# A change to a kernel

A Trainium2 kernel in raw Bass. Each change is traced through the code before it is run; then its result is given, and at the end why.

## The inputs

From the reference program:

~~~python
D_MODEL = 1024
BATCH = 1
SEQ = 256
DEPTH = 1
PLE_DIM = 256
D_CONF = D_MODEL // 2
D_SC = D_MODEL // 2
N_GROUPS_CONF = 8
N_GROUPS_SC = 8
CONF_KERNEL = 31
SC_KERNEL = 3
FFN_KERNEL = 3
D_FF = 2816
EPS = 1e-6
W_IN_COLS = 2 * D_CONF + 3 * D_SC + 2 * D_MODEL
HEAD_DIM = 64
SWA_Q_HEADS = 8
SWA_KV_HEADS = 2
SWA_GROUP = SWA_Q_HEADS // SWA_KV_HEADS
WINDOW = 128
DIFF_HEADS = 4
DIFF_V_DIM = 2 * HEAD_DIM
SWA_WIDTH = SWA_Q_HEADS * HEAD_DIM
DIFF_WIDTH = DIFF_HEADS * DIFF_V_DIM
MIX_WIDTH = SWA_WIDTH + DIFF_WIDTH
QA_COLS = SWA_Q_HEADS * HEAD_DIM
KA_COLS = SWA_KV_HEADS * HEAD_DIM
VA_COLS = SWA_KV_HEADS * HEAD_DIM
QB_COLS = DIFF_HEADS * 2 * HEAD_DIM
KB_COLS = DIFF_HEADS * 2 * HEAD_DIM
VB_COLS = DIFF_HEADS * DIFF_V_DIM
IN_COLS = QA_COLS + KA_COLS + VA_COLS + QB_COLS + KB_COLS + VB_COLS
Q_BLOCK = 128
D_FF_2 = 4 * D_MODEL
CONV_WIDTH = 3
_drawn_inputs = setup_inputs
def setup_inputs(seed=0):
    out = dict(first_inputs(seed))
    for name, value in second_inputs(seed + 1).items():
        if name != "x":
            out[name + "_2"] = value
    return out
def setup_inputs(seed=0):
    import zlib
    import numpy as np
    out = dict(_drawn_inputs(seed))
    spreads = {}
    factors = {'b_gate': 8.0,
     'ln_a_b': 4.768,
     'conv_f_b': 4.076,
     'g_ple': 5.335,
     'diff_lq1_2': 6.161,
     'diff_lk1_2': 5.218,
     'conv_b_2': 3.421,
     'diff_lq2_2': 64.0,
     'diff_lk2_2': 64.0}
    for name, (base, spread) in spreads.items():
        noise = np.random.default_rng([zlib.crc32(name.encode()), seed]).standard_normal(out[name].shape)
        drawn = base * np.exp(spread * noise) if base else spread * noise
        out[name] = __import__('jax').numpy.asarray(drawn.astype(out[name].dtype))
    for name, factor in factors.items():
        out[name] = (out[name] * factor).astype(out[name].dtype)
    return out
~~~

## The kernel

This version passes the check below. Parts that the changes do not touch are left out, as marked.

~~~python
import math
from contextlib import ExitStack
import numpy as np
import concourse.bass as bass
from concourse import mybir
P = 128
TOK = 256
D = 1024
DC = D // P
D_CONF = D_SC = 512
CK = D_CONF // P
TAPS_A, TAPS_B, TAPS_F = 31, 3, 3
# ... lines 13 to 33 left out
RING = 4
SQ_RING = 6
LEAD = 3
# ... lines 37 to 89 left out
for _step in STEPS:
    _tiles = [IN2_TILES[_step["unit"]]] if _step["unit"] is not None else []
    _y_tiles = [("y", _c) for _c in _step["y_chunks"][:1] if _c < LATE_Y]
    _v_tiles = [("v_T", _step["v_trans"])] if _step["v_trans"] is not None else []
# ... lines 94 to 97 left out
CHUNK0 = {}
_n = 0
for _name, _chunks in [("h_in", DC), ("s", CK), ("a", CK), ("mix", DC), ("f", FC), ("y", DC), ("f2", FC2)]:
    CHUNK0[_name] = _n
# ... lines 102 to 108 stand in the diff
SQ, ADD = {}, {}
for _name in NORMS:
    for _c in range(CK if _name == "ln" else DC):
        for _key in [("final", _c), ("final_g", _c)] if _name == "final" else [(_name, _c)]:
            SQ[_key] = len(SQ) + 1
            if _name != "up2" and 0 < _c < (CK if _name == "ln" else DC) - (_name not in ALL_ADDED):
                ADD[_key] = len(ADD) + 1
SQ_SRC0 = {"up": 0, "gate": DC, "final": 2 * DC, "up2": 3 * DC}
SCALES = {"in": 1, "up": 2, "gate": 3, "final": 4, "up2": 5}
SCALED0 = {"in": 0, "up": IN_DEFERRED, "gate": IN_DEFERRED + 2 * FC,
           "up2": IN_DEFERRED + 2 * FC + DC}
TAP0 = {"up": 0, "up2": FC}
# ... lines 121 to 130 stand in the diff
    if u < UNIT0["b_out"]:
        return 4 <= u and (u % 2 == 1 or u % RING == 0 and u > IN_DEFERRED)
    if u < UNIT0["up"]:
        return u % 2 == 1 and u not in (UNIT0["ple"] + 1, UNIT0["ple"] + 3)
    if UNIT0["gate"] + LEAD <= u < UNIT0["in2"] or u == UNIT0["down"] + LEAD:
        return False
    return u % RING == 3 and u != UNIT0["up"] + LEAD
VEC_COLS = [("g_mix", DC), ("b_gate", 2 * DC), ("conv_a_w", CK * TAPS_A), ("conv_a_b", CK),
            ("ln_a_g", CK), ("ln_a_b", CK), ("conv_b_w", CK * TAPS_B), ("g_ffn", DC),
# ... lines 140 to 157 left out
MAPS = [("swa", h, 0) for h in SWA_ORDER] + [("diff", h, m) for h in range(4) for m in range(2)]
# ... lines 159 to 183 left out
        r[t] = ("src_ready", CHUNK0["y"] + tile[1] + (2 if tile[1] < 4 else 1)) if tile[0] == "y" else \
# ... lines 185 to 187 left out
def build(nc, d):
# ... lines 189 to 191 left out
    with ExitStack() as ctx:
# ... lines 193 to 228 left out
        h_hi = sb("h_hi", [P, DC, TOK], f32r)
# ... lines 230 to 244 left out
        last_sq = sb("last_sq", [P, 2, TOK])
        scales = sb("scales", [P, 2, TOK])
        ev = [sb(f"ev{i}", [P, TOK]) for i in range(4)]
# ... lines 248 to 266 left out
        cv_pad = place("cv_pad", [P, CK, TOK + TAPS_B - 1])
# ... lines 268 to 285 left out
        row_sum = place("row_sum", [P, 16, 2])
        rden = place("rden", [P, 16, 2])
        y_ss = place("y_ss", [P, 5, 2])
        y_ms, y_rstd = place("y_ms", [P, 5, 2]), place("y_rstd", [P, 5, 2])
        bank = [ctx.enter_context(nc.psum_tensor(f"bank{i}", [P, 512], f32)) for i in range(8)]
        stat, rbc = bank[4], bank[5]
        a_pad = [bank[6], bank[7], bank[4], bank[5]]
        late_y = [bank[6], bank[7]]
        score_ps, probT_ps, pv_ps = [bank[6], bank[7]], bank[4], bank[5]
        def y_tile(c):
            if c >= LATE_Y:
                return late_y[(c - LATE_Y) % 2][:, 0:TOK]
            half = c % 2 if c < 4 else 0
            return bank[IN2_TILE["y", c - half] % RING][:, half * TOK:(half + 1) * TOK]
        def vcol(name, i):
# ... lines 301 to 308 stand in the diff
            return slice(HALF * half, HALF * half + HALF)
        def block_cols(m):
            if m < N_SWA:
                return ((0, P + 1), (PIECE, 3 * PIECE - 2))
# ... lines 313 to 318 left out
        vec_in, const_in, p_in = sem("vec_in"), sem("const_in"), sem("p_in")
        raw_in = [sem(f"raw_in{i}") for i in range(RING)]
        hi_ready = sem("hi_ready")
        lo_ready = [sem(f"lo_ready{i}") for i in range(RING)]
        unit_done = sem("unit_done")
        src_ready = sem("src_ready")
        op_hi, op_lo = sem("op_hi"), sem("op_lo")
        p_hi_ready, p_lo_ready = sem("p_hi_ready"), sem("p_lo_ready")
        sq_src = sem("sq_src")
        sq_ready = sem("sq_ready")
# ... lines 329 to 331 left out
        ms_ready = sem("ms_ready")
        ms_step = sem("ms_step")
        pow_step = sem("pow_step")
        scales_ready = sem("scales_ready")
# ... lines 336 to 338 left out
        scaled = sem("scaled")
        gg_ready = sem("gg_ready")
        rstd_ready = sem("rstd_ready")
# ... lines 342 to 345 left out
        sig_ready = sem("sig_ready")
        pad_ready = sem("pad_ready")
# ... lines 348 to 357 left out
        taps_done = sem("taps_done")
        gelu_ready = sem("gelu_ready")
        res_step = sem("res_step")
        pg_ready = sem("pg_ready")
        copied = sem("copied")
# ... lines 363 to 383 left out
        def slot(u):
            return u % RING
# ... lines 386 to 397 left out
        def _(sp):
            def load(name, i, wait, col=0):
                s, n = wait
                if n is not None:
                    sp.wait_ge(lo_ready[s], n)
# ... lines 403 to 417 left out
            sp.dma_start(vec[:], d["vec"]).then_inc(vec_in, 16)
# ... lines 419 to 422 left out
            for name, units, _ in PHASES:
# ... lines 424 to 435 left out
                if name == "gate":
                    sp.wait_ge(unit_done, UNIT0["gate"])
                    sp.dma_start(dist[:], d["dist"].rearrange("p (c t) -> p c t", c=2)
                                 ).then_inc(dist_in, 16)
                if name == "up2":
                    sp.wait_ge(unit_done, UNIT0["up2"])
                    sp.dma_start(post_gain[:], d["post_gain"].partition_broadcast(P)
                                 ).then_inc(post_gain_in, 16)
            for n in range(4):
                b, half = divmod(n, 2)
                sp.wait_ge(out_ready, n + 1)
                sp.dma_start(d["out"].rearrange("p (b n) -> p b n", b=2)[:, b, o_cols(half)],
                             X_tok[:, b, o_cols(half)]).then_inc(stored, 16)
            sp.wait_ge(stored, 16 * 4)
        @block.gpsimd
        def _(pool):
            nc.gpsimd.memset(minus_half[:], -0.5).then_inc(pool_const, 1)
            pool.wait_ge(pool_const, 1)
            def rest_of_unit(u, it=0, blocks=None):
                if u < N_UNITS and on_pool(u):
# ... lines 456 to 458 left out
                    nc.gpsimd.tensor_tensor(w_lo[s][:, cols], raw[s][:, cols],
                                            w_hi[s][:, cols].bitcast(f32), ALU.subtract
                                            ).then_inc(lo_ready[s], 1)
            def add_square(name, c):
# ... lines 463 to 465 left out
                pool.wait_ge(sq_ready, SQ[name, c])
# ... lines 467 to 471 left out
            def power(name):
                pool.wait_ge(ms_ready, NORM[name] + 1)
                nc.gpsimd.tensor_tensor(rstd[:, 0:2], mean_sq[:, 0:2], minus_half[:, 0:2], ALU.pow
                                        ).then_inc(rstd_ready, 1)
            def fill_pads():
                pool.wait_ge(unit_done, UNIT0["gate"])
# ... lines 478 to 480 left out
                for col in (P, 2 * PIECE - 2):
                    nc.gpsimd.tensor_copy(
                        score[:, 0:N_SWA, col].rearrange("p (j g) -> p j g", g=2),
# ... lines 484 to 489 stand in the diff
                    pool.wait_ge(p_hi_ready, c + 1)
                    nc.gpsimd.tensor_tensor(p_lo[:, c, :], p_raw[:, c, :],
                                            p_hi[:, c, :].bitcast(f32), ALU.subtract
# ... lines 493 to 495 left out
            rest_of_unit(UNIT0["b_out"] - 1 + LEAD)
            rest_of_unit(UNIT0["b_out"] + LEAD)
            power("ln")
            for u in range(UNIT0["b_out"] + 1, UNIT0["o"]):
                rest_of_unit(u + LEAD)
            for c in range(DC):
                rest_of_unit(UNIT0["o"] + c + LEAD)
                add_square("up", c)
            for j in range(RING):
                rest_of_unit(UNIT0["up"] + j + LEAD)
# ... lines 506 to 529 left out
            pool.wait_ge(ms_ready, NORM["final"] + 1)
# ... lines 531 to 533 left out
            nc.gpsimd.tensor_tensor(rstd_in2[:], rstd[:, 0:2], rstd[:, 2:4], ALU.mult
                                    ).then_inc(rstd_ready, 1)
            for n, step in enumerate(STEPS):
# ... lines 537 to 543 left out
                if 3 <= n < 3 + DC:
                    c = n - 3
                    if c == 0:
                        pool.wait_ge(h_lo_ready, DEFERRED0["in2"] + DC)
                        pool.wait_ge(scales_ready, SCALES["final"])
                        pool.wait_ge(vec_in, 16)
                    nc.gpsimd.tensor_scalar(X[:, c, :], X[:, c, :], vcol("g_final", c), None,
                                            ALU.mult).then_inc(x_final, 1)
# ... lines 552 to 561 left out
            pool.wait_ge(sq_src, SQ_SRC0["up2"] + 1)
            for c in range(1, DC):
                pool.wait_ge(res_step, DC + c + 1)
                nc.gpsimd.tensor_tensor(X[:, c, :], tmp[c % 4][:], X[:, c, :], ALU.add
                                        ).then_inc(sq_src, 1)
# ... lines 567 to 581 left out
        def _(act):
            def round_unit(u, it=0, blocks=None):
# ... lines 584 to 586 left out
                if on_side(u):
                    act.wait_ge(unit_done, UNIT0["out2"])
                elif u >= RING:
                    act.wait_ge(unit_done, RING * it + (u - RING + 1))
                nc.scalar.activation(hi_of(u)[:, cols], raw[s][:, cols], ACT.Copy).then_inc(hi_ready, 1)
            def ahead(u):
                if u + LEAD < N_UNITS:
                    round_unit(u + LEAD)
            def square(name, c, source, scale=1.0):
# ... lines 596 to 611 left out
                nc.scalar.activation(to, source, ACT.Square, scale=scale).then_inc(sq_ready, 1)
            def gained(name, c, gain):
                nc.scalar.activation((h2_hi if name in ("in", "in2") else h_hi)[:, c, :],
                                     X[:, c, :], ACT.Copy, scale=gain).then_inc(h_hi_ready, 1)
            def gained_and_squared(norm, name, c, gain):
                act.wait_ge(sq_src, SQ_SRC0[norm] + c + 1)
                gained(name, c, gain)
                square(norm, c, X[:, c, :])
            def keep_scales(name, parts=1):
                act.wait_ge(rbc_ready, NORM[name] + 1)
                nc.scalar.activation(scales[:, 0:parts, :].rearrange("p s t -> p (s t)"),
                                     rbc[:, 0:parts * TOK], ACT.Copy).then_inc(scales_ready, 1)
            def round_chunk(n, hi):
                act.wait_ge(src_ready, n + 1)
                nc.scalar.activation(hi, src[n % 2][:], ACT.Copy).then_inc(op_hi, 1)
# ... lines 627 to 633 stand in the diff
                act.wait_ge(x_in[c // 2], 16)
                gained("in", c, g_first[:, c:c + 1])
            for u in (1, 2):
                round_unit(u)
            for n in range(DC // 2):
                to = sumsq[:].rearrange("p s t -> p (s t)") if n == 0 else sq_pair[n - 1][:]
                nc.scalar.activation(to, X[:, 2 * n:2 * n + 2, :].rearrange("p c t -> p (c t)"),
# ... lines 641 to 657 stand in the diff
            act.wait_ge(p_in, 16)
            for c in range(2):
                nc.scalar.activation(p_hi[:, c, :], p_raw[:, c, :], ACT.Copy
                                     ).then_inc(p_hi_ready, 1)
            for i in range(CK):
                for r in range(3):
                    u = 8 + 3 * i + r
                    ahead(u)
                    if r == 0 and i > 0:
                        round_s(i - 1)
# ... lines 668 to 674 stand in the diff
                u = 20 + n
                ahead(u)
                if n == 0:
                    round_s(CK - 1)
                if u == LN_MEAN + 1:
                    for c in range(CK):
                        act.wait_ge(ln_step, c + 1)
# ... lines 682 to 688 stand in the diff
                nc.scalar.activation(branch[:, 2 * i:2 * i + 2, :].rearrange("p c t -> p (c t)"),
                                     bank[slot(TILE0["ple"] + i)][:], ACT.Copy
                                     ).then_inc(branch_ready, 1)
            def silu_sigmoid(c):
                act.wait_ge(ln_step, CK + c + 1)
                nc.scalar.activation(ev[c][:], conv[:, c, :], ACT.Sigmoid,
                                     bias=vcol("ln_a_b", c), scale=vcol("ln_a_g", c)
                                     ).then_inc(silu_ready, 1)
            def round_a(c):
                round_chunk(CHUNK0["a"] + c, a_hi[:, c, :])
# ... lines 699 to 713 left out
            for i in range(4):
                ahead(UNIT0["a_out"] + i)
                act.wait_ge(src_ready, CHUNK0["mix"] + 2 * i + 2)
                nc.scalar.activation(h2_hi[:, 2 * i:2 * i + 2, :].rearrange("p c t -> p (c t)"),
                                     bank[slot(TILE0["a_out"] + i)][:], ACT.Copy).then_inc(op_hi, 2)
# ... lines 719 to 721 left out
            def round_hidden(n0, j, q):
                act.wait_ge(src_ready, j + (n0 + 1))
                nc.scalar.activation(f_hi[:, ds(j, 1), :], src[q][:], ACT.Copy).then_inc(op_hi, 1)
            def gelu(name, j, q, per_pair):
                act.wait_ge(taps_done, 2 * per_pair * j + (TAPS_DONE0[name] + 2))
                nc.scalar.activation(ev[q][:], cg[q][:], ACT.Gelu_apprx_tanh).then_inc(gelu_ready, 1)
            def feed_forward(name, it, value_conv, w, b, first=False, last_blocks=None):
                base, t0, n0 = UNIT0[name], TILE0[name], FF_CHUNK0[name]
                per_pair = 2 if value_conv else 1
                for n in range(RING):
# ... lines 732 to 742 left out
                    if r == 0 or value_conv:
                        act.wait_ge(scaled, RING * it + (SCALED0[name] + n + 1))
# ... lines 745 to 770 left out
            for c in range(DC):
# ... lines 772 to 778 left out
                act.wait_ge(scaled, SCALED0["gate"] + c + 1)
                tile = bank[slot(TILE0["gate"] + c)][:, 0:TOK]
                nc.scalar.activation(tile, tile, ACT.Sigmoid).then_inc(pg_ready, 1)
# ... lines 782 to 787 left out
            def copy_v(i):
# ... lines 789 to 791 left out
                nc.scalar.activation(to, bank[slot(IN2_TILE["v_T", i])][:, 0:TOK].rearrange(
                    "p (b n) -> p b n", b=2), ACT.Copy).then_inc(v_ready, 1)
# ... lines 794 to 805 left out
            def y_squares(i):
                act.wait_ge(y_done, 2 * (8 if i == 0 else 8 + 2 * i))
                for b in range(2):
                    part = y_a[:, b, :] if i == 0 else y_b[:, b, P * (i - 1):P * i]
# ... lines 810 to 836 left out
            def keep_branch(name, norm, c, unit, gain):
                act.wait_ge(unit_done, unit + 1)
# ... lines 839 to 860 left out
            def o_squares(half, b):
                if b == 0:
                    act.wait_ge(half_done, half + 1)
                else:
                    act.wait_ge(unit_done, UNIT0["down2"] + 16 * (half + 1))
                if half or b:
                    act.wait_ge(o_ss_done, 2 * half + b)
                nc.scalar.activation(o_sq[:], o_tile(half, b)[:], ACT.Square, scale=D ** -0.5,
                                     accum_out=o_ss[:, b, half:half + 1]).then_inc(o_ss_done, 1)
# ... lines 870 to 880 left out
        def _(dve):
            def rest_of_unit(u, it=0, blocks=None):
# ... lines 883 to 887 left out
                nc.vector.tensor_tensor(lo_of(u)[:, cols], raw[s][:, cols],
                                        hi_of(u)[:, cols].bitcast(f32), ALU.subtract
                                        ).then_inc(lo_ready[s], 1)
            def ahead(u):
                if u + LEAD < N_UNITS:
                    rest_of_unit(u + LEAD)
            def gained_rest(name, c, gain):
                hi, lo = (h2_hi, h2_lo) if name in ("in", "in2") else (h_hi, h_lo)
# ... lines 896 to 899 left out
            def add_squares(name):
                for c in range(1, DC - 1):
                    n = ADD[name, c]
                    dve.wait_ge(sq_ready, SQ[name, c])
# ... lines 904 to 907 left out
            def mean_square(name):
                dve.wait_ge(stat_ready, NORM[name] + 1)
                first = nc.vector.tensor_scalar(mean_sq[:, 0:2], stat[:, 0:2], EPS, None, ALU.add)
                if name != "final":
                    first.then_inc(ms_ready, 1)
# ... lines 913 to 915 left out
                nc.vector.reciprocal(inv_ms[:], mean_sq[:, 0:2]).then_inc(ms_step, 1)
                dve.wait_ge(ms_step, 2)
                nc.vector.tensor_tensor(mean_sq[:, 2:4], stat[:, 2:4], inv_ms[:], ALU.mult
                                        ).then_inc(ms_step, 1)
# ... lines 920 to 925 stand in the diff
                    dve.wait_ge(scales_ready, SCALES[name])
                tile = bank[slot(t)][:, 0:TOK]
                nc.vector.tensor_tensor(tile, tile, scales[:, 0, :], ALU.mult).then_inc(scaled, 1)
            def src_free(n):
                if n >= 2:
                    dve.wait_ge(op_lo, n - 1)
            def rest_of_chunk(n, hi, lo):
                dve.wait_ge(op_hi, n + 1)
                nc.vector.tensor_tensor(lo, src[n % 2][:], hi.bitcast(f32), ALU.subtract
# ... lines 935 to 938 left out
            for i in (0, 1):
                nc.vector.memset(a_pad[i][:, 0:TAPS_A - 1], 0.0).then_inc(memset_done, 1)
            nc.vector.memset(cv_pad[:, :, 0:TAPS_B - 1], 0.0).then_inc(memset_done, 1)
# ... lines 942 to 947 left out
            for n in range(1, DC // 2):
                dve.wait_ge(sq_ready, 2 * n + 2)
# ... lines 950 to 953 left out
            def conv_steps(first, last):
                for n in range(first, min(last, 2 * TAPS_A)):
                    pair, k = divmod(n, TAPS_A)
                    tap = TAPS_A - 1 if k == 0 else k - 1
                    for r in range(2):
                        i = 2 * pair + r
                        w = vcol("conv_a_w", i * TAPS_A + tap)
                        if k == 0:
                            dve.wait_ge(pad_ready, i + 1)
                            nc.vector.tensor_scalar(conv[:, i, :], a_pad[i][:, tap:tap + TOK],
                                                    w, vcol("conv_a_b", i), ALU.mult, ALU.add
                                                    ).then_inc(conv_step, 1)
                        else:
                            dve.wait_ge(conv_step, 2 * n + r - 1)
                            nc.vector.scalar_tensor_tensor(conv[:, i, :], a_pad[i][:, tap:tap + TOK],
                                                           w, conv[:, i, :], ALU.mult, ALU.add
                                                           ).then_inc(conv_step, 1)
            def conv_beside(u):
                first = sum(CONV_STEPS[:u])
# ... lines 973 to 1007 stand in the diff
                                        ALU.subtract).then_inc(op_lo, 1)
            for i in range(CK):
                for r in range(3):
                    u = 8 + 3 * i + r
                    ahead(u)
# ... lines 1013 to 1019 stand in the diff
                        dve.wait_ge(unit_done, u + 1)
                        nc.vector.tensor_tensor(s_tile(i), s_tile(i), sconv[:, i % 2, :], ALU.mult
                                                ).then_inc(src_ready, 1)
                    conv_beside(u)
# ... lines 1024 to 1030 stand in the diff
                                                ).then_inc(sconv_step, 1)
                        for tap in (0, 1):
                            dve.wait_ge(sconv_step, 3 * i + 1 + tap)
                            nc.vector.scalar_tensor_tensor(sc if tap == 0 else sconv[:, i % 2, :],
                                                           cv_pad[:, i, tap:tap + TOK],
                                                           vcol("conv_b_w", 3 * i + tap), sc,
                                                           ALU.mult, ALU.add).then_inc(sconv_step, 1)
            for n in range(2 * DC):
                ahead(20 + n)
                conv_beside(20 + n)
                if n == 0:
                    rest_s(CK - 1)
            def gate_branch(i):
                dve.wait_ge(unit_done, UNIT0["b_out"] + i + 1)
# ... lines 1045 to 1062 left out
            def affine(c):
                dve.wait_ge(ln_step, CK + c + 1)
                nc.vector.tensor_scalar(tmp[c][:], conv[:, c, :], vcol("ln_a_g", c),
                                        vcol("ln_a_b", c), ALU.mult, ALU.add).then_inc(affine_done, 1)
            def silu_chunk(c):
# ... lines 1068 to 1071 left out
                nc.vector.tensor_tensor(src[n % 2][:], tmp[c][:], ev[c][:], ALU.mult
                                        ).then_inc(src_ready, 1)
# ... lines 1074 to 1107 left out
            def gated(i):
                dve.wait_ge(unit_done, UNIT0["a_out"] + i + 1)
                dve.wait_ge(gates_ready, 2 * DC)
                tile = bank[slot(TILE0["a_out"] + i)][:]
                nc.vector.tensor_tensor(tile, tile, pair_of(gate_a, i), ALU.mult).then_inc(mix_step, 1)
            def mixed(i):
                dve.wait_ge(mix_step, 4 + i + 1)
                tile = bank[slot(TILE0["a_out"] + i)][:]
                nc.vector.tensor_tensor(tile, tile, pair_of(mix, i), ALU.add).then_inc(src_ready, 2)
            def rest_mixed(i):
                dve.wait_ge(op_hi, CHUNK0["mix"] + 2 * i + 2)
# ... lines 1119 to 1129 left out
            def add_to_x(name, c, source, wait):
                dve.wait_ge(*wait)
                nc.vector.tensor_tensor(X[:, c, :], source, X[:, c, :], ALU.add
                                        ).then_inc(sq_src, 1)
# ... lines 1134 to 1147 left out
            def tap(name, k, tile, c, source, col, w):
                if k == 1:
                    dve.wait_ge(tap_ready, tile + (TAP0[name] + 1))
                else:
                    dve.wait_ge(taps_done, 2 * tile + (TAPS_DONE0[name] + 1))
                nc.vector.scalar_tensor_tensor(c[:, k:TOK], source[:, 0:TOK - k],
                                               vcol(w, 3 * col + (2 - k)), c[:, k:TOK],
                                               ALU.mult, ALU.add).then_inc(taps_done, 1)
            def value_tap(name, k, j, q, w):
                tap(name, k, 2 * j + 1, cv[q], bank[slot(TILE0[name] + 2 * q + 1)], 2 * j + 1, w)
            def multiply(name, j, q, value_conv):
                if value_conv:
                    dve.wait_ge(taps_done, 4 * j + (TAPS_DONE0[name] + 4))
                    value = cv[q][:]
                else:
                    dve.wait_ge(scaled, 2 * j + (SCALED0[name] + 2))
# ... lines 1164 to 1166 left out
                nc.vector.tensor_tensor(src[q][:], value, ev[q][:], ALU.mult
                                        ).then_inc(src_ready, 1)
# ... lines 1169 to 1214 left out
            for c in range(DC + 1):
# ... lines 1216 to 1221 left out
                if c > 0:
                    tile = bank[slot(TILE0["gate"] + c - 1)][:, 0:TOK]
                    dve.wait_ge(pg_ready, c)
# ... lines 1225 to 1233 left out
            def copy_out(tile, unit):
                kind, i = tile
                source = bank[slot(IN2_TILE[tile])]
                dve.wait_ge(unit_done, UNIT0["in2"] + unit + 1)
                dve.wait_ge(scales_ready, SCALES["final"])
# ... lines 1239 to 1244 left out
                nc.vector.scalar_tensor_tensor(to, source[:, 0:TOK], scale, scales[:, 0, :],
                                               ALU.mult, ALU.mult).then_inc(copied, 1)
            def biased_max(m):
# ... lines 1248 to 1255 left out
                nc.vector.scalar_tensor_tensor(
# ... lines 1257 to 1259 left out
                    ALU.mult, ALU.add).then_inc(bias_done, 1)
# ... lines 1261 to 1264 left out
            def denominators(m):
                kind, h, part = MAPS[m]
# ... lines 1267 to 1272 left out
                nc.vector.tensor_scalar(rden[:, m, :], rden[:, m, :], neg_lam[:, 0:1], None,
                                        ALU.mult).then_inc(den_done, 1)
            def scaled_output(m):
                kind, h, part = MAPS[m]
# ... lines 1277 to 1293 left out
            def y_mean_square(i):
                dve.wait_ge(y_ss_done, 2 * (i + 1))
                nc.vector.tensor_scalar(y_ms[:, i, :], y_ss[:, i, :], 1.0 / (512 if i == 0 else P),
                                        EPS, ALU.mult, ALU.add).then_inc(y_ms_done, 1)
# ... lines 1298 to 1303 left out
            def y_gained(c):
# ... lines 1305 to 1308 left out
                if c < 4:
                    nc.vector.tensor_scalar(src[n % 2][:], source, vcol("swa_out_g_2", c), None,
                                            ALU.mult).then_inc(src_ready, 1)
                else:
                    nc.vector.tensor_scalar(src[n % 2][:], source, vcol("diff_subln_g_2", 0),
                                            1.0 - LAMBDA_INIT, ALU.mult, ALU.mult
                                            ).then_inc(src_ready, 1)
# ... lines 1316 to 1362 left out
            for c in range(DC):
                if c >= 4:
                    dve.wait_ge(sq_src, SQ_SRC0["up2"] + c - 3)
# ... lines 1366 to 1375 left out
            for n in range(1, DC // 2):
                dve.wait_ge(sq_ready, SQ["up2", 2 * n + 1])
# ... lines 1378 to 1383 left out
            def with_gain(half, b):
                dve.wait_ge(o_ss_done, 2 * half + b + 1)
                nc.vector.tensor_tensor(o_gain[:, b, o_cols(half)], o_tile(half, b)[:],
                                        post_gain[:, o_cols(half)], ALU.mult).then_inc(o_gained, 1)
# ... lines 1388 to 1391 left out
            def add_result(b, half):
                dve.wait_ge(o_gained, 2 * half + b + 1)
                nc.vector.scalar_tensor_tensor(X_tok[:, b, o_cols(half)], o_gain[:, b, o_cols(half)],
                                               o_rstd[:, b:b + 1], X_tok[:, b, o_cols(half)],
                                               ALU.mult, ALU.add).then_inc(out_ready, 1)
            for r in range(32):
# ... lines 1398 to 1405 left out
                if r == 2:
                    rest_of_hidden(CHUNK0["f2"], FC2 - 1, 1)
# ... lines 1408 to 1417 left out
            o_mean_square(1)
            with_gain(1, 1)
            dve.wait_ge(o_rstd_done, 2)
            add_result(1, 0)
            add_result(1, 1)
        sems = dict(pad_ready=pad_ready, sig_ready=sig_ready, src_ready=src_ready,
                    mix_step=mix_step, branch_ready=branch_ready, gates_ready=gates_ready,
                    sq_src=sq_src, pg_ready=pg_ready, taps_done=taps_done, copied=copied,
                    v_ready=v_ready, sconv_step=sconv_step, op_lo=op_lo)
        @block.tensor
        def _(pe):
            def bank_free(t, it=0, per_it=0):
                if t >= RING:
                    name, n = RELEASE[t - RING]
                    pe.wait_ge(sems[name], per_it * it + n)
            def unit_here(u, it=0):
                pe.wait_ge(lo_ready[slot(u)], it + (u // RING + 1))
            def products(ps, s, block0, ks, hi, lo, start, stop, ready=None, w=None):
                w_of = w or (w_hi[s], w_lo[s])
                for n, k in enumerate(ks):
                    if ready is not None:
                        pe.wait_ge(*ready(k))
                    b = block0 + n
                    wh, wl = (part[:, b * P:(b + 1) * P] for part in w_of)
                    nc.tensor.matmul(ps, wh, hi[:, k, :], start=start and n == 0, stop=False)
                    nc.tensor.matmul(ps, wh, lo[:, k, :], start=False, stop=False)
                    last = nc.tensor.matmul(ps, wl, hi[:, k, :], start=False,
                                            stop=stop and n == len(ks) - 1)
                return last
            def lagging(tiles, ks, hi, lo, hi_here, lo_here, start, stop):
                for k in list(ks) + [None]:
# ... lines 1449 to 1454 left out
                    if k != ks[0]:
                        behind = ks[-1] if k is None else k - 1
                        pe.wait_ge(*lo_here(behind))
                        for ps, s in tiles:
# ... lines 1459 to 1461 left out
                            if stop and k is None:
                                last.then_inc(unit_done, 1)
            def chunk_rounded(name):
                return lambda k: (op_hi, CHUNK0[name] + k + 1)
            def deferred_rounded(name):
                return lambda k: (h_hi_ready, DEFERRED0[name] + k + 1)
            def chunk_ready(name):
                return lambda k: (op_lo, CHUNK0[name] + k + 1)
            def deferred_ready(name):
                return lambda k: (h_lo_ready, DEFERRED0[name] + k + 1)
            def mean_squares(name):
                col = ones_over[:, 0:1] if name == "ln" else ones_over[:, P:P + 1]
                parts = ["final", "final_g"] if name == "final" else [name]
                chunks = CK if name == "ln" else DC
                sums = (sumsq,) if name in ALL_ADDED else (sumsq, last_sq)
                if name == "in":
                    sums = (sumsq[:, 0:1, :], sumsq[:, 1:2, :])
                    pe.wait_ge(sum_ready, ADD["in", DC - 2])
                elif name == "up2":
                    sums = (sumsq[:, 0:1, :], sumsq[:, 1:2, :])
# ... lines 1482 to 1492 stand in the diff
                last.then_inc(stat_ready, 1)
            def broadcast_rsqrt(name):
                pe.wait_ge(rstd_ready, NORM[name] + 1)
                for n, values in enumerate([rstd_in2, rstd] if name == "final" else [rstd]):
# ... lines 1497 to 1501 left out
            def plain_units(name, count, hi, lo, ready=None, norm=None, start=0):
                for i in range(start, count):
                    u, t = UNIT0[name] + i, TILE0[name] + i
                    unit_here(u)
                    bank_free(t)
                    products(bank[slot(t)][:, 0:TOK], slot(u), 0, range(DC), hi, lo, True, True,
                             ready if i == 0 else None).then_inc(unit_done, 1)
# ... lines 1509 to 1512 left out
            def first_pair(name, hi, lo, rounded, ready, norm=None, late=2):
                u, t = UNIT0[name], TILE0[name]
                tiles = [(bank[slot(t + n)][:, 0:TOK], slot(u + n)) for n in range(2)]
                for n, (ps, s) in enumerate(tiles):
                    unit_here(u + n)
                    bank_free(t + n)
                    products(ps, s, 0, range(DC - late), hi, lo, True, False,
                             ready if n == 0 else None)
                lagging(tiles, range(DC - late, DC), hi, lo, rounded, ready, False, True)
                if norm:
                    mean_squares(norm)
            def keep_warm(count, to):
                for _ in range(count):
                    nc.tensor.matmul(to, ones_over[:, 0:P], ones_over[:, 0:P], start=True, stop=True)
# ... lines 1527 to 1533 stand in the diff
                    nc.tensor.matmul(ps, wh, h2_lo[:, k, :], start=False, stop=False)
                unit_here(u)
                for k in range(DC):
                    last = nc.tensor.matmul(ps, w_lo[slot(u)][:, k * P:(k + 1) * P], h2_hi[:, k, :],
                                            start=False, stop=k == DC - 1)
                last.then_inc(unit_done, 1)
# ... lines 1540 to 1546 stand in the diff
                hi, lo = (h2_hi, h2_lo) if early else (h_hi, h_lo)
                first = 0
                if u == 1:
                    pe.wait_ge(hi_ready, u + 1)
                    rounded_first(u)
# ... lines 1552 to 1566 stand in the diff
                    bank_free(24 + n, it, RING)
                    products(bank[slot(24 + n)][:, 0:TOK], slot(24 + n), 0, range(DC), h_hi, h_lo,
                             True, True).then_inc(unit_done, 1)
            for u in range(IN_STATIC, UNIT0["b_out"]):
                unit_here(u)
                bank_free(u)
                products(bank[slot(u)][:, 0:TOK], slot(u), 0, range(DC), h_hi, h_lo, True, True
                         ).then_inc(unit_done, 1)
                if u == LN_MEAN:
                    for c in range(CK):
                        if c == 0:
                            pe.wait_ge(conv_step, 4 * TAPS_A)
# ... lines 1579 to 1581 left out
            def paired_units(name, i, k, hi, lo, ready):
# ... lines 1583 to 1589 left out
                last.then_inc(unit_done, 1)
# ... lines 1591 to 1602 left out
            def up_units(name, it):
                per_it = {"up": (4, 2), "up2": (8, 8)}[name]
                for n in range(RING):
# ... lines 1606 to 1608 left out
                    products(bank[slot(t)][:, 0:TOK], slot(u), 0, range(DC), h_hi, h_lo, True, True
                             ).then_inc(unit_done, 1)
            first_pair("up", h_hi, h_lo, deferred_rounded("up"), deferred_ready("up"), norm="up")
            for n in (2, 3):
# ... lines 1613 to 1615 left out
                products(bank[slot(t)][:, 0:TOK], slot(u), 0, range(DC), h_hi, h_lo, True, True
                         ).then_inc(unit_done, 1)
# ... lines 1618 to 1621 left out
            def down_tile(name, i, t, it, per_tile, ready=None):
                k = BLOCKS[name]
                for r in range(per_tile):
# ... lines 1625 to 1631 left out
                    products(bank[slot(t)][:, 0:TOK], slot(u), 0, range(k * r, k * r + k),
                             f_hi, f_lo, r == 0, r == per_tile - 1, ready).then_inc(unit_done, 1)
# ... lines 1634 to 1636 left out
            def project(u):
# ... lines 1638 to 1646 left out
                products(bank[slot(t)][:, 0:TOK], slot(UNIT0["in2"] + u), first, range(first, DC),
                         h2_hi, h2_lo, first == 0, True).then_inc(unit_done, 1)
            def transpose_v(i):
                t = IN2_TILE["v_T", i]
                bank_free(t)
                pe.wait_ge(copied, COPIED[V_TILES[i]])
# ... lines 1653 to 1656 left out
            def score_part(m, b):
                kind, h, part = MAPS[m]
# ... lines 1659 to 1667 left out
            def score_pair(m):
                kind, h, _ = MAPS[m]
                pe.wait_ge(copied, COPIED["q_a", h % 4] if kind == "swa" else COPIED["q_b", h])
# ... lines 1671 to 1701 left out
            def y_transposes(c):
# ... lines 1703 to 1708 left out
                else:
                    pe.wait_ge(src_ready, CHUNK0["y"] + c - 1)
# ... lines 1711 to 1715 left out
            def out2_part(i, first, end):
# ... lines 1717 to 1727 left out
                if end == DC:
                    last.then_inc(unit_done, 1)
            for n, step in enumerate(STEPS):
                if n >= len(IN2_TILES) and step["out2"] is not None:
                    i, chunks = step["out2"]
# ... lines 1733 to 1780 left out
            last.then_inc(unit_done, 1)
            pe.wait_ge(sq_src, SQ_SRC0["up2"] + DC)
            for b in range(2):
                if b == 1:
                    pe.wait_ge(scales_ready, SCALES["up2"])
# ... lines 1786 to 1798 left out
            for half in range(2):
# ... lines 1800 to 1802 left out
                for r in range(by_unit):
# ... lines 1804 to 1814 left out
                    last.then_inc(unit_done, 1)
            for b in range(2):
                for r in range(FC2 // 2 - RING, FC2 // 2):
# ... lines 1818 to 1823 left out
                    if b == 1:
                        last.then_inc(unit_done, 1)
# ... lines 1826 to 1834 left out
def kernel(**inputs):
# ... lines 1836 to 1850 left out
    parts = {"q_a": q_a, "k_a": w2[:, 512:640], "v_a": w2[:, 640:768], "q_b": w2[:, 768:1280],
# ... lines 1852 to 1891 left out
~~~

## The check

Each version is built for the chip and then run in the instruction-level simulator with its race detector on. The run must end, and the outputs must be finite and agree with the reference within bounds. A version can fail by a data race, a semaphore race, a deadlock, NaN or inf, wrong values, a read of memory that it has not written, or a refusal by the build. The simulator fills memory that was never written with NaN and refuses most reads of bytes that still belong to an earlier tile.

## Change 1, to the kernel above

~~~diff
--- before.py
+++ after.py
@@ -102,7 +102,7 @@
     _n += _chunks
 DEFERRED0 = {"in": 0, "up": DC, "gate": 2 * DC, "in2": 3 * DC, "up2": 4 * DC}
 IN_DEFERRED = 8
-IN_STATIC, LN_MEAN = 32, 34
+IN_HALVES, IN_STATIC, LN_MEAN = 24, 32, 34
 NORMS = ["in", "ln", "up", "gate", "final", "post", "up2"]
 NORM = {name: i for i, name in enumerate(NORMS)}
 ALL_ADDED = ("up", "gate")
@@ -121,10 +121,9 @@
 TAPS_DONE0 = {"up": 0, "up2": 2 * FC}
 GELU0 = {"up": 0, "up2": FC}
 FF_CHUNK0 = {"up": CHUNK0["f"], "up2": CHUNK0["f2"]}
-CONV_STEPS = [{6: 1, 7: 3}.get(u, 0) if u < 8 else (2, 1, 2)[(u - 8) % 3] if u < 20 else
-              (3, 3, 3, 2)[u % 4] if u < LN_MEAN else 0 for u in range(36)]
+CONV_STEPS = [0 if u < 8 else (2, 1, 2)[(u - 8) % 3] if u < 20 else 3 if u < LN_MEAN else 0
+              for u in range(36)]
 assert sum(CONV_STEPS[:LN_MEAN]) >= 2 * TAPS_A
-IN_CHUNKS = [[], [0], [1, 2], [3, 4], [5, 6], [7], [], []]
 def on_pool(u):
     if UNIT0["in2"] <= u < UNIT0["up2"] + LEAD:
         return False
@@ -301,8 +300,11 @@
             return vec[:, ds(COL[name] + i, 1)]
         X_tok = branch[:].rearrange("p c t -> p (c t)").rearrange("p (b n) -> p b n", b=2)
         xT_ps = [[bank[6], bank[7]], [bank[4], bank[5]]]
+        def in_tile(u):
+            half = u // RING % 2 if u < IN_HALVES else 0
+            return bank[slot(u)][:, half * TOK:(half + 1) * TOK]
         def s_tile(i):
-            return bank[slot(10 + 3 * i)][:, 0:TOK]
+            return in_tile(10 + 3 * i)
         def o_tile(half, b):
             return bank[slot(TILE0["down2"] + 2 * half + b)]
         def o_cols(half):
@@ -484,6 +486,8 @@
                         sinks[:].rearrange("p (g j) -> p j g", g=2)).then_inc(pads_done, 1)
             power("in")
             for u in range(1, UNIT0["b_out"] - 1):
+                if u + LEAD in (5, 7, 9):
+                    pool.wait_ge(lo_ready[slot(u + LEAD - 1)], (u + LEAD - 1) // RING + 1)
                 rest_of_unit(u + LEAD)
                 if u in (24, 26):
                     c = u // 2 - 12
@@ -627,7 +631,7 @@
             def load_table(function):
                 nc.scalar.activation(unused, zeros, function)
             act.wait_ge(memset_done, 1)
-            load_table(ACT.Copy)
+            load_table(ACT.Sigmoid)
             round_unit(0)
             act.wait_ge(g_first_in, 16)
             for c in range(DC):
@@ -641,17 +645,29 @@
                                      ACT.Square).then_inc(sq_ready, 2)
             for u in range(3):
                 ahead(u)
-            load_table(ACT.Sigmoid)
             keep_scales("in")
-            for u in range(IN_DEFERRED):
-                if u >= 3:
-                    ahead(u)
-                if u % 2:
-                    act.wait_ge(scaled, u + 1)
-                    nc.scalar.activation(ev[u // 2][:], bank[slot(u)][:, 0:TOK], ACT.Sigmoid
-                                         ).then_inc(sig_ready, 1)
-                for c in IN_CHUNKS[u]:
-                    round_chunk(CHUNK0["h_in"] + c, h_hi[:, c, :])
+            def gate_sigmoid(i):
+                act.wait_ge(scaled, 2 * i + 2)
+                nc.scalar.activation(ev[i][:], in_tile(2 * i + 1), ACT.Sigmoid).then_inc(sig_ready, 1)
+            def round_in(c):
+                round_chunk(CHUNK0["h_in"] + c, h_hi[:, c, :])
+            ahead(3)
+            gate_sigmoid(0)
+            round_in(0)
+            round_in(1)
+            ahead(4)
+            ahead(5)
+            gate_sigmoid(1)
+            round_in(2)
+            round_in(3)
+            round_in(4)
+            round_in(5)
+            ahead(6)
+            ahead(7)
+            round_in(6)
+            round_in(7)
+            gate_sigmoid(2)
+            gate_sigmoid(3)
             def round_s(i):
                 act.wait_ge(src_ready, CHUNK0["s"] + i + 1)
                 nc.scalar.activation(s_hi[:, i, :], s_tile(i), ACT.Copy).then_inc(op_hi, 1)
@@ -668,7 +684,7 @@
                     if r == 0:
                         act.wait_ge(unit_done, u + 1)
                         act.wait_ge(pad_ready, i + 1)
-                        nc.scalar.activation(ev[i][:], bank[slot(u)][:, 0:TOK], ACT.Copy
+                        nc.scalar.activation(ev[i][:], in_tile(u), ACT.Copy
                                              ).then_inc(sig_ready, 1)
             act.wait_ge(vec_in, 16)
             for n in range(2 * DC):
@@ -682,7 +698,7 @@
                         square("ln", c, conv[:, c, :])
                 act.wait_ge(unit_done, u + 1)
                 g, c, b = (gate_b, n, DC + n) if n < DC else (gate_a, n - DC, n - DC)
-                nc.scalar.activation(g[:, c, :], bank[slot(u)][:, 0:TOK], ACT.Sigmoid,
+                nc.scalar.activation(g[:, c, :], in_tile(u), ACT.Sigmoid,
                                      bias=vcol("b_gate", b)).then_inc(gates_ready, 1)
             def keep_embedding(i):
                 act.wait_ge(unit_done, UNIT0["ple"] + i + 1)
@@ -920,6 +936,12 @@
                 dve.wait_ge(ms_step, 3)
                 nc.vector.tensor_scalar(mean_sq[:, 2:4], mean_sq[:, 2:4], EPS, None, ALU.add
                                         ).then_inc(ms_ready, 1)
+            def scale_in(u):
+                dve.wait_ge(unit_done, u + 1)
+                if u == 0:
+                    dve.wait_ge(scales_ready, SCALES["in"])
+                nc.vector.tensor_tensor(in_tile(u), in_tile(u), scales[:, 0, :], ALU.mult
+                                        ).then_inc(scaled, 1)
             def scale_tile(name, n, t, u, it=0):
                 dve.wait_ge(unit_done, RING * it + (u + 1))
                 if isinstance(it, int) and n == 0:
@@ -973,35 +995,49 @@
                 conv_steps(first, first + CONV_STEPS[u])
             ahead(0)
             mean_square("in")
-            for u in (1, 2):
-                ahead(u)
-            for u in range(IN_DEFERRED):
-                if u >= 3:
-                    ahead(u)
-                scale_tile("in", u, u, u)
-                for c in IN_CHUNKS[u]:
+            dve.wait_ge(rstd_ready, 1)
+            ahead(1)
+            def in_sources(first):
+                for c in (first, first + 1):
                     n = CHUNK0["h_in"] + c
                     src_free(n)
                     nc.vector.scalar_tensor_tensor(src[n % 2][:], X[:, c, :], g_first[:, c:c + 1],
                                                    rbc[:, 0:TOK], ALU.mult, ALU.mult
                                                    ).then_inc(src_ready, 1)
-                    if c == DC - 1:
-                        dve.wait_ge(src_ready, n + 1)
-                        for i in (2, 3):
-                            nc.vector.memset(a_pad[i][:, 0:TAPS_A - 1], 0.0).then_inc(memset_done, 1)
-                if u % 2:
-                    i = u // 2
-                    dve.wait_ge(sig_ready, i + 1)
-                    if i >= 2:
-                        dve.wait_ge(memset_done, 8)
-                    nc.vector.tensor_tensor(a_pad[i][:, TAPS_A - 1:TAPS_A - 1 + TOK],
-                                            bank[slot(u - 1)][:, 0:TOK], ev[i][:], ALU.mult
-                                            ).then_inc(pad_ready, 1)
-                for c in IN_CHUNKS[u]:
+            def in_rests(first):
+                for c in (first, first + 1):
                     rest_of_chunk(CHUNK0["h_in"] + c, h_hi[:, c, :], h_lo[:, c, :])
-                if u == 5:
-                    dve.wait_ge(vec_in, 16)
-                conv_beside(u)
+            def pad_a(i):
+                dve.wait_ge(sig_ready, i + 1)
+                if i >= 2:
+                    dve.wait_ge(memset_done, 8)
+                nc.vector.tensor_tensor(a_pad[i][:, TAPS_A - 1:TAPS_A - 1 + TOK], in_tile(2 * i),
+                                        ev[i][:], ALU.mult).then_inc(pad_ready, 1)
+            scale_in(0)
+            scale_in(1)
+            in_sources(0)
+            pad_a(0)
+            in_rests(0)
+            ahead(3)
+            scale_in(2)
+            scale_in(3)
+            in_sources(2)
+            pad_a(1)
+            in_rests(2)
+            in_sources(4)
+            in_rests(4)
+            ahead(5)
+            in_sources(6)
+            dve.wait_ge(src_ready, CHUNK0["h_in"] + DC)
+            for i in (2, 3):
+                nc.vector.memset(a_pad[i][:, 0:TAPS_A - 1], 0.0).then_inc(memset_done, 1)
+            in_rests(6)
+            for i in (2, 3):
+                scale_in(2 * i)
+                scale_in(2 * i + 1)
+                pad_a(i)
+            ahead(7)
+            dve.wait_ge(vec_in, 16)
             def rest_s(i):
                 dve.wait_ge(op_hi, CHUNK0["s"] + i + 1)
                 nc.vector.tensor_tensor(s_lo[:, i, :], s_tile(i), s_hi[:, i, :].bitcast(f32),
@@ -1013,7 +1049,7 @@
                     if r == 1:
                         dve.wait_ge(sig_ready, CK + i + 1)
                         dve.wait_ge(unit_done, u + 1)
-                        nc.vector.tensor_tensor(cv_pad[:, i, TAPS_B - 1:], bank[slot(u)][:, 0:TOK],
+                        nc.vector.tensor_tensor(cv_pad[:, i, TAPS_B - 1:], in_tile(u),
                                                 ev[i][:], ALU.mult).then_inc(pad_ready, 1)
                     if r == 2:
                         dve.wait_ge(sconv_step, 3 * i + 3)
@@ -1024,7 +1060,7 @@
                     if r == 0 and i > 0:
                         rest_s(i - 1)
                     if r == 1:
-                        sc = bank[slot(u)][:, 0:TOK]
+                        sc = in_tile(u)
                         dve.wait_ge(pad_ready, CK + i + 1)
                         nc.vector.tensor_scalar(sc, cv_pad[:, i, 2:2 + TOK],
                                                 vcol("conv_b_w", 3 * i + 2), None, ALU.mult
@@ -1482,11 +1518,11 @@
                     pe.wait_ge(pair_sum, DC // 2 - 1)
                 else:
                     pe.wait_ge(sum_ready, ADD[parts[-1], chunks - len(sums)])
-                if name not in ALL_ADDED + ("up2", "in"):
-                    pe.wait_ge(sq_ready, SQ[parts[-1], chunks - 1])
                 for n in range(len(parts)):
                     for b in range(2):
                         for k, part in enumerate(sums):
+                            if part is last_sq and b == 0:
+                                pe.wait_ge(sq_ready, SQ[parts[n], chunks - 1])
                             last = nc.tensor.matmul(stat[:, 2 * n + b:2 * n + b + 1],
                                                     part[:, n, b * P:(b + 1) * P], col,
                                                     start=k == 0, stop=k == len(sums) - 1)
@@ -1527,7 +1563,7 @@
             pe.wait_ge(memset_done, 2)
             keep_warm(WARM_UP, rbc[:, 0:P])
             def rounded_first(u):
-                ps = bank[slot(u)][:, 0:TOK]
+                ps = in_tile(u)
                 for k in range(DC):
                     wh = w_hi[slot(u)][:, k * P:(k + 1) * P]
                     nc.tensor.matmul(ps, wh, h2_hi[:, k, :], start=k == 0, stop=False)
@@ -1540,7 +1576,8 @@
             for u in range(24):
                 if u != 1:
                     unit_here(u)
-                bank_free(u)
+                if u >= 2 * RING:
+                    bank_free(u - RING)
                 early = u < IN_DEFERRED
                 ready = deferred_ready("in") if u == 0 else \
                     chunk_ready("h_in") if u == IN_DEFERRED else None
@@ -1552,15 +1589,17 @@
                     continue
                 if u in (2, 3):
                     first = DC - 2 if u == 2 else DC // 2
-                    products(bank[slot(u)][:, 0:TOK], slot(u), 0, range(first), hi, lo, True, False)
+                    products(in_tile(u), slot(u), 0, range(first), hi, lo, True, False)
                     if u == 2:
                         pe.wait_ge(memset_done, 3)
                         mean_squares("in")
                     else:
                         pe.wait_ge(ident_in, 16)
                         broadcast_rsqrt("in")
-                products(bank[slot(u)][:, 0:TOK], slot(u), first, range(first, DC), hi, lo,
+                products(in_tile(u), slot(u), first, range(first, DC), hi, lo,
                          first == 0, True, ready).then_inc(unit_done, 1)
+            for u in range(IN_HALVES, IN_HALVES + RING):
+                bank_free(u - RING)
             with pe.Fori(0, 2, 1) as it:
                 for n in range(RING):
                     unit_here(24 + n, it)
~~~

### Trace

1. Hunks in order.
- Constants: `IN_HALVES = 24`; `CONV_STEPS` rewritten; `IN_CHUNKS` removed.
- `in_tile(u)`: half `u // 4 % 2` of `bank[u % 4]` for u < 24; `s_tile` uses it.
- Pool: a wait on `lo_ready` before units 5, 7, 9.
- ACT: the first table load becomes Sigmoid; the early loop is unrolled; reads go through `in_tile`.
- DVE: `scale_in`; a wait `rstd_ready >= 1`; the early loop is unrolled; `ahead` is called only for 0, 1, 3, 5, 7.
- PE `mean_squares`: the `sq_ready` wait moves inside the loop.
- PE: `bank_free(u - RING)` from u = 8; four waits before the `Fori`.

2. Is `CONV_STEPS` enough? For u = 8..19 the sum is 4·5 = 20; for u = 20..33 it is 14·3 = 42. The total is 62 = 2·31, so the assert holds. `conv_step` reaches 124 = `4 * TAPS_A` in `conv_beside(33)`, before PE waits at u = 34. The first conv step comes after the DVE's `vec_in` wait. Pair 1 starts at n = 31, in `conv_beside(23)` (steps 29..31), waiting on `pad_ready` 3 and 4, set long before.

3. Do the dropped DVE `ahead` calls lose an increment? The DVE now covers units 3, 4, 6, 8, 10, then 11 onward.
- `on_pool` for u < b_out is `4 <= u and (u odd or u % 4 == 0 and u > 8)`. So 5, 7, 9 belong to Pool, and 4, 6, 8, 10 to DVE.
- The dropped calls `ahead(2)`, `ahead(4)`, `ahead(6)` name units 5, 7, 9.
- The head of the DVE `rest_of_unit` is left out. PE's count `u // RING + 1` allows one increment per unit, which Pool supplies, so the counts stand.

4. The new Pool waits are `lo_ready[0] >= 2` (unit 4), `lo_ready[2] >= 2` (unit 6) and `lo_ready[0] >= 3` (unit 8). Each value is met by exactly that DVE unit. A cycle? DVE waits `rstd_ready >= 1` before `ahead(1)`. Pool's `power("in")` precedes the loop and needs only `ms_ready` 1, from `mean_square("in")` earlier on DVE. No cycle forms.

5. Are the waits between ACT and DVE satisfiable in the new order?
- ACT `ahead(3)` rounds unit 6 and needs `unit_done >= 3`. `gate_sigmoid(0)` needs `scaled` 2; `round_in(0,1)` need `src_ready` 1, 2. DVE supplies these without needing anything later on ACT.
- DVE `ahead(3)` needs unit 6 rounded, which is done.
- ACT `ahead(4)` and `ahead(5)` need `unit_done` 4 and 5. PE unit 4 needs `lo_ready[0] >= 2` from DVE `ahead(1)` and no bank wait.
- `gate_sigmoid(1)` needs `scaled` 4. `pad_a(1)` needs `sig_ready` 2. `in_sources(2)` precedes it and needs `op_lo` 1, 2.
- ACT `ahead(6)` and `ahead(7)` need `unit_done` 6 and 7. Unit 5 needs Pool, which needs unit 4's lo; unit 6 needs DVE `ahead(3)`.
- `round_in(6,7)` need `src_ready` 7, 8. DVE `ahead(5)` needs unit 8 rounded earlier.
- `scale_in(7)` needs `unit_done` 8. Unit 7 needs Pool, which waits on unit 6's lo.
The order closes without deadlock, and `op_hi`, `op_lo`, `src_ready`, `scaled`, `sig_ready` and `pad_ready` keep their totals and sequence.

6. The bank mapping: units 0–3 write columns 0:256 of banks 0–3, units 4–7 columns 256:512, units 8–11 columns 0:256 again. PE waits `bank_free(u - 4)`, that is `RELEASE[u - 8]`, only for u ≥ 8. Byte reuse is guarded, since unit 8 waits for tile 0's release. The loop before the `Fori` adds `RELEASE[16..19]`, and unit 24 + n waits `RELEASE[20 + n]`. For `has_written`: unit 4's `start=True` clears bank 0's bits but not its data, and unit 0's group is complete, so values survive.

7. Is the bank free of other engines when PE writes the other half? Take unit 4, writing `bank[0][:, 256:512]`.
- Its waits: `unit_here(4)` gives `lo_ready[0] >= 2`; `bank_free` is skipped; `ready` is None.
- That increment comes from DVE `ahead(1)`, which is issued before `scale_in(0)`.
- `scale_in(0)` waits `unit_done >= 1` and `scales_ready >= 1`, then reads and writes `bank[0][:, 0:256]`.
- `scales_ready` follows `rbc_ready`, raised by `broadcast_rsqrt` inside unit 3. After it PE runs 12 matmuls to end unit 3, then 24 matmuls of unit 4.
- Nothing makes `scale_in(0)` wait for `unit_done >= 5`, and nothing makes unit 4 wait for `scaled` or `pad_ready`.
- `pad_a(0)` later reads `in_tile(0)` again, with only `sig_ready >= 1`.
All 128 partitions are involved on both sides, so bank and quadrant coincide. The Trainium skill, "PSUM — Partial Sum Buffer", states that two engines on one bank × quadrant collide even at disjoint columns, and that the guard must go by bank rather than address. The removed `bank_free(4)`, which waited for tile 0's release, was that guard. The PE write and DVE access to bank 0 are unordered.

8. Does the pattern repeat? Unit 5 writes bank 1's upper half after Pool's lo for unit 5 only. `scale_in(1)` and `gate_sigmoid(0)` touch the lower half with no edge to it. In the middle, unit 13 (bank 1, upper half) waits `RELEASE[5]`, while DVE works on `in_tile(9)` in bank 1 through `sc`; no wait joins them. At the end, unit 23 waits `RELEASE[15]` while tile 19 (`s_tile(3)`) in bank 3 is still read by `round_s(3)` and `rest_s(3)`.

9. `mean_squares`: for "ln" and "final", `sums = (sumsq, last_sq)`, and `part is last_sq` fires at b = 0, k = 1, ahead of the first read of `last_sq[:, n]`. For "final" n = 0 waits on `SQ["final", 7]` and n = 1 on `SQ["final_g", 7]`, each matching its slice. The other names never hold `last_sq`, and had no such wait.

10. `rbc` (bank 5) and `stat` (bank 4): `in_sources(0)` reads `rbc` after `scale_in(0)` saw `scales_ready`, so ACT's read has ended. The memsets of `a_pad[2]`, `a_pad[3]` follow `src_ready >= 8`, and `pad_a(2)` waits `memset_done >= 8`. The Trainium skill, "ScalarE: Activation LUTs", says copy is in every set and loads are placed by the compiler, so the table change is harmless.

11. Weighing: counts, deadlock checks and byte-level reuse close. The open fault is the missing order between PE writes into one half of a bank and DVE or ACT accesses to the other half. It exists in the wait structure on every schedule, first at unit 4 against `scale_in(0)` on bank 0. The residual doubt is whether the detector flags disjoint columns of one bank; the check names a PSUM bank conflict among its races. The forecast is a data race.

Verdict before the run: it fails with a data race (chance of passing: 25 in 100).

### Result

The version failed with a data race.

~~~text
PsumBankConflict: PSUM bank conflict (core 0): DVE READ(bank0) and the earlier PE WRITE(bank0) both use PSUM bank 0, partitions 0-31, and nothing orders them: the earlier instruction is PE instruction #129 and engine DVE is only synchronized with PE instructions through #106.
Prior Instruction I-3990 :  PE Matmult out=[dt.float32@bank0_set+256:[[512, 128], [1, 256]]] in=[dt.float32r@h2_lo_83_set+768:[[2048, 128], [1, 256]], dt.float32r@w_hi0_70_set+384:[[1408, 128], [1, 128]]] start_tensor_calc=False stop_tensor_calc=False tile_size=(128, 128) tile_position=(0, 0) 
Current Instruction I-2218 : DVE TensorTensor wait:S[scales_ready]>=1 out=[dt.float32@bank0_set:[[512, 128], [1, 256]]] in=[dt.float32@bank0_set:[[512, 128], [1, 256]], dt.float32@scales_108_set:[[512, 128], [1, 256]]] op=AluOpType.mult  update:S[scaled]++1
~~~

## Why change 1 failed

Another version passed the same check. Against the failing version (the hunks that bear on the fault; 3 others are left out):

~~~diff
--- before.py
+++ after.py
@@ -102,7 +102,11 @@
     _n += _chunks
 DEFERRED0 = {"in": 0, "up": DC, "gate": 2 * DC, "in2": 3 * DC, "up2": 4 * DC}
 IN_DEFERRED = 8
-IN_HALVES, IN_STATIC, LN_MEAN = 24, 32, 34
+IN_STATIC, LN_MEAN = 32, 34
+IN_VALUES = (0, 2, 4)
+IN_BANKS = {1: 0, 3: 1, 5: 2, 6: 3, 7: 1}
+IN_FREE = {4: ("ms_ready", 1), 7: ("sig_ready", 2), 8: ("sig_ready", 1), 9: ("sig_ready", 4),
+           10: ("sig_ready", 3), 11: ("pad_ready", 4)}
 NORMS = ["in", "ln", "up", "gate", "final", "post", "up2"]
 NORM = {name: i for i, name in enumerate(NORMS)}
 ALL_ADDED = ("up", "gate")
@@ -289,6 +293,7 @@
         bank = [ctx.enter_context(nc.psum_tensor(f"bank{i}", [P, 512], f32)) for i in range(8)]
         stat, rbc = bank[4], bank[5]
         a_pad = [bank[6], bank[7], bank[4], bank[5]]
+        a_value = [pad[:, TAPS_A - 1:TAPS_A - 1 + TOK] for pad in a_pad]
         late_y = [bank[6], bank[7]]
         score_ps, probT_ps, pv_ps = [bank[6], bank[7]], bank[4], bank[5]
         def y_tile(c):
@@ -301,8 +306,9 @@
         X_tok = branch[:].rearrange("p c t -> p (c t)").rearrange("p (b n) -> p b n", b=2)
         xT_ps = [[bank[6], bank[7]], [bank[4], bank[5]]]
         def in_tile(u):
-            half = u // RING % 2 if u < IN_HALVES else 0
-            return bank[slot(u)][:, half * TOK:(half + 1) * TOK]
+            if u < IN_DEFERRED:
+                return a_value[IN_VALUES.index(u)] if u in IN_VALUES else bank[IN_BANKS[u]][:, 0:TOK]
+            return bank[slot(u)][:, 0:TOK]
         def s_tile(i):
             return in_tile(10 + 3 * i)
         def o_tile(half, b):
@@ -1562,6 +1566,7 @@
                     nc.tensor.matmul(to, ones_over[:, 0:P], ones_over[:, 0:P], start=True, stop=True)
             pe.wait_ge(memset_done, 2)
             keep_warm(WARM_UP, rbc[:, 0:P])
+            pe.wait_ge(memset_done, 5)
             def rounded_first(u):
                 ps = in_tile(u)
                 for k in range(DC):
@@ -1576,8 +1581,11 @@
             for u in range(24):
                 if u != 1:
                     unit_here(u)
-                if u >= 2 * RING:
-                    bank_free(u - RING)
+                if u in IN_FREE:
+                    name, n = IN_FREE[u]
+                    pe.wait_ge(sems[name], n)
+                elif u >= 12:
+                    bank_free(u)
                 early = u < IN_DEFERRED
                 ready = deferred_ready("in") if u == 0 else \
                     chunk_ready("h_in") if u == IN_DEFERRED else None
~~~

`in_tile(u)` puts unit 0 in `bank[0][:, 0:256]` and unit 4 in `bank[0][:, 256:512]` (4 // 4 % 2 = 1). The message matches: I-3990 writes `bank0_set+256` from `w_hi0`, I-2218 is `scale_in(0)`, waiting on `scales_ready >= 1`. That wait orders DVE behind PE only through `broadcast_rsqrt("in")` inside unit 3 (likely #106). Unit 4 waits only for `lo_ready[0] >= 2`, raised by DVE `ahead(1)` before `scale_in(0)`. The passing kernel's `bank_free(u)` held unit 4 until tile 0's release; `if u >= 2 * RING` skips it.

The rule stands in the message and in the Trainium skill, "PSUM — Partial Sum Buffer": two engines must be ordered per bank × quadrant, even at disjoint columns.

The repair cures it. Halves are gone: units 0, 2, 4 write `a_value` in banks 6, 7, 4, and units 1, 3, 5, 6, 7 take banks 0, 1, 2, 3, 1. Each reuse waits through `IN_FREE`: unit 4 for `ms_ready` 1 (`stat` read), unit 7 for `sig_ready` 2, unit 8 for `sig_ready` 1, unit 9 for `sig_ready` 4, unit 10 for `sig_ready` 3, unit 11 for `pad_ready` 4. `bank_free(u)` returns from u = 12, and `memset_done >= 5` likely covers the pad memsets of banks 6 and 7.

By that page a chip is harmed where the accesses overlap in time: a collision error, wrong reads, dropped writes (not run).

The trace in hindsight. The forecast was right. Step 7 decided it: it named unit 4 against `scale_in(0)` on bank 0, the pair in the message. Two sentences are false, and neither bears on the fault. Step 9 says that only "ln" and "final" hold `last_sq`. By the printed lines "post", which is in `NORMS` and not in `ALL_ADDED`, also gets `(sumsq, last_sq)` and fell under the old `sq_ready` wait; the moved wait covers it in the same way. Step 11 says that the check names a PSUM bank conflict among its races, but the check as printed names only a data race and a semaphore race. Step 3 rested on the left-out head of the DVE `rest_of_unit`; steps 6 to 8 rested on `RELEASE` values that are not printed. The result settles the doubt of step 11: the detector flags disjoint columns of one bank. The further conflicts of step 8 (units 5, 13, 23) were not run, since the check stopped at the first; the passing version has none of them, as it drops the half-bank mapping and waits `bank_free(u)` again from u = 12.

To carry over. When a change packs two matmul output tiles into the halves of one PSUM bank and relaxes the release wait, check for each PE write that every DVE or ACT access to the other half is ordered with it. Disjoint columns give no protection.
